# A change to a kernel

A Trainium2 kernel in raw Bass. Each change is traced through the code before it is run; then its result is given, and at the end why.

## The inputs

From the reference program:

~~~python
D_MODEL = 1024
BATCH = 1
SEQ = 512
DEPTH = 1
SSD_EXPAND = 2
D_INNER = SSD_EXPAND * D_MODEL
SSD_HEAD_DIM = 64
SSD_HEADS = D_INNER // SSD_HEAD_DIM
SSD_GROUPS = 8
SSD_STATE = 128
SSD_CONV = 5
SSD_CHUNK = 128
CONV_DIM = D_INNER + 2 * SSD_GROUPS * SSD_STATE
ATTN_HEAD_DIM = 64
ATTN_Q_HEADS = D_MODEL // ATTN_HEAD_DIM
ATTN_KV_HEADS = 4
ATTN_WIDTH = ATTN_Q_HEADS * ATTN_HEAD_DIM
KV_WIDTH = ATTN_KV_HEADS * ATTN_HEAD_DIM
WINDOW = 128
BLOCK = 128
N_BUCKETS = 32
MAX_DISTANCE = 128
D_FF = 4 * D_MODEL
EPS = 1e-6
IN_SPLITS = (D_INNER, CONV_DIM, 2 * SSD_HEADS, ATTN_WIDTH, KV_WIDTH, KV_WIDTH, 2 * D_MODEL)
N_IN = sum(IN_SPLITS)
N_MEM = 256
MIX_WIDTH = D_MODEL
M_HEADS = 4
M_WIDTH = MIX_WIDTH // 2
M_DV = M_WIDTH // M_HEADS
M_DK = M_DV // 2
CONV_K = 4
CHUNK = 64
F_BIAS_LO = 3.0
F_BIAS_HI = 6.0
A_HEADS = 4
A_DV = 128
A_WIDTH = A_HEADS * A_DV
Q_LORA = 256
KV_LORA = 128
NOPE_DIM = 128
ROPE_DIM = 64
A_QK = NOPE_DIM + ROPE_DIM
ROPE_THETA = 10000.0
X_HEADS = 4
def setup_inputs(seed=0):
    out = dict(first_inputs(seed))
    for name, value in second_inputs(seed + 1).items():
        if name != "x":
            out[name + "_2"] = value
    return out
def setup_inputs(seed=0):
    import zlib
    import numpy as np
    out = dict(_drawn_inputs(seed))
    spreads = {}
    factors = {'d_skip': 2.787,
     'attn_sink': 8.0,
     'norm_mix_g_2': 4.614,
     'conv_b_2': 7.895,
     'b_igate_2': 64.0,
     'm_out_g_2': 8.0,
     'cq_norm_g_2': 8.0,
     'ckv_norm_g_2': 6.325,
     'qk_norm_q_2': 8.0,
     'qk_norm_k_2': 8.0,
     'a_out_g_2': 7.409,
     'norm_x_g_2': 8.0,
     'norm_mem_g_2': 8.0,
     'xq_norm_g_2': 8.0,
     'xk_norm_g_2': 8.0,
     'norm_ffn_g_2': 4.51}
    for name, (base, spread) in spreads.items():
        noise = np.random.default_rng([zlib.crc32(name.encode()), seed]).standard_normal(out[name].shape)
        drawn = base * np.exp(spread * noise) if base else spread * noise
        out[name] = __import__('jax').numpy.asarray(drawn.astype(out[name].dtype))
    for name, factor in factors.items():
        out[name] = (out[name] * factor).astype(out[name].dtype)
    return out
~~~

## The kernel

This version passes the check below. Parts that the changes do not touch are left out, as marked.

~~~python
from contextlib import ExitStack
import numpy as np
import concourse.bass as bass
from concourse import mybir
F32 = mybir.dt.float32
F32R = mybir.dt.float32r
I32 = mybir.dt.int32
ALU = mybir.AluOpType
ACT = mybir.ActivationFunctionType
AX = mybir.AxisListType
P = 128
S = 512
T = S // P
D = 1024
DB = D // P
EPS = 1e-6
NEG = -1e30
D_INNER, GROUPS, STATE, HEADS, HD = 2048, 8, 128, 32, 64
R = HEADS // GROUPS
# ... lines 20 to 28 left out
BUCKETS, WINDOW = 32, 128
D_FF = 4 * D
M_HEADS, M_DV, M_DK = 4, 128, 64
CONV2 = 4
IF0, CQ0, CKV0, KR0, IN2 = 1536, 1544, 1800, 1928, 1992
A_HEADS, NOPE, ROPE, A_DV = 4, 128, 64, 128
A_QK = NOPE + ROPE
X_HEADS, X_HD, N_MEM = 4, 128, 256
ARENA = 10240
PIECES = 4
def build_program(nc, io, out):
    ctx = ExitStack()
    with ctx:
        def sb(name, shape, dt=F32):
            return ctx.enter_context(nc.sbuf_tensor(name, shape, dt))
        semaphores = {}
        def sem(name):
            if name not in semaphores:
                semaphores[name] = ctx.enter_context(nc.semaphore(name))
            return semaphores[name]
        raw = sb("w_raw", [P, 2, 2048])
        w_hi = sb("w_hi", [P, 2, 2048], F32R)
        w_lo = sb("w_lo", [P, 2, 2048], F32R)
        h_hi = sb("h_hi", [P, DB, S], F32R)
        h_lo = sb("h_lo", [P, DB, S], F32R)
        with nc.sbuf_tensor("a_free_hi", [P, 16, S], F32) as a_free_hi, nc.sbuf_tensor("a_free_lo", [P, 16, S], F32) as a_free_lo:
# ... lines 55 to 59 left out
        banks = [ctx.enter_context(nc.psum_tensor(f"bank{i}", [P, 512], F32)) for i in range(8)]
        ident = sb("ident", [P, P])
        m_le = sb("m_le", [P, P])
        m_ge = sb("m_ge", [P, P])
        m_gt = sb("m_gt", [P, P], F32R)
# ... lines 65 to 71 stand in the diff
        small = sb("small", [P, 128])
        ones = one[:].broadcast_to([P, P])
# ... lines 74 to 76 left out
        def A(off, n):
            return arena[:, off:off + n]
        xa = xT[:].rearrange("p b s -> p (b s)")
        col_at = {}
        col_loads = []
        ncol = 0
# ... lines 83 to 89 left out
        def colv(name, i=0, n=1, p0=0, p1=P):
            c = col_at[name] + i
            return cols[p0:p1, c:c + n]
# ... lines 93 to 115 left out
        column("ffn", blocks_of(io["norm_ffn_g_2"][0]), 8)
        column("qn", io["qk_norm_q_2"][:, 0:NOPE], 1)
# ... lines 118 to 126 stand in the diff
        col_at["d_skip"] = ncol
        wide_loads.append((ncol, 32, io["d_skip"][0]))
        ncol += 32
        col_at["dt_bias"] = ncol
        wide_loads.append((ncol, 64, io["dt_bias"][0].rearrange("d h -> (d h)")))
        ncol += 64
# ... lines 133 to 138 stand in the diff
        col_at["pos"] = ncol
        ncol += T
# ... lines 141 to 145 left out
        col_turned = sem("col_turned")
        def col_tile_rows(i):
# ... lines 148 to 154 stand in the diff
                mm = pe.transpose(bank[:, (i - first) * P:(i - first) * P + n], col_in[0:n, i, :], ident[0:n, 0:n])
            mm.then_inc(col_turned, 1)
# ... lines 157 to 162 left out
        def cols_sync(sp, loads, loaded):
# ... lines 164 to 171 stand in the diff
        class Linear:
            made = []
            panels = blocks = 0
# ... lines 175 to 180 stand in the diff
                Linear.made.append(self)
# ... lines 182 to 184 left out
        w_in2 = rows_of(io["w_in_2"][0])
        def column_panels(w, c0, n, width=256):
# ... lines 187 to 199 left out
        L_ssd = []
# ... lines 201 to 204 left out
        L_gate_ssd = Linear(4, DB, 256, [0, 128], column_panels(w_in, GATE0, 4))
# ... lines 206 to 219 left out
        def mlp_linears(w1, w2):
# ... lines 221 to 224 left out
                            tall(w2, half * 16, D)))
# ... lines 226 to 242 stand in the diff
        wo_x = rows_of(io["wo_x_2"][0])
        L_ox = Linear(2, 4, 512, [0, 128, 256, 384], column_panels(wo_x, 0, 2, 512))
        L_mlp.append(mlp_linears(io["w_ff1_2"][0], io["w_ff2_2"][0]))
        raw_landed = [sem("raw_landed0"), sem("raw_landed1")]
        split_hi = sem("split_hi")
        split_ready = sem("split_ready")
        acc_ready = sem("acc_ready")
        acc_free = sem("acc_free")
        const_loaded = sem("const_loaded")
# ... lines 252 to 261 left out
        def landed_at(panel):
            return 16 * sum(L.parts * len([i for i in range(L.n) if L.p0 + i <= panel and (panel - L.p0 - i) % 2 == 0])
                            for L in Linear.made)
        def last_block(panel):
            for L in Linear.made:
                if L.p0 <= panel < L.p0 + L.n:
                    return L.b0 + (panel - L.p0 + 1) * L.nb
            raise ValueError(panel)
# ... lines 270 to 276 left out
        def dve_link(ins):
            steps["dve"] += 1
            ins.then_inc(dve_steps, 1)
            nc.vector.wait_ge(dve_steps, steps["dve"])
        def counted(semaphore, before):
            return lambda k: (semaphore, before + k + 1)
        def pe_panel(pe, L, i, j0, X, koff=0, ntok=S, only=None, ready=None, ks=None):
# ... lines 284 to 306 left out
        def pe_panel_rows(pe, L, i, X, ready, koff=0):
# ... lines 308 to 313 left out
            for k in range(L.kb):
                pe.wait_ge(*ready(k))
                for blk, off in blocks:
                    c = k * L.w + off
                    wh, wl = w_hi[:, slot, c:c + P], w_lo[:, slot, c:c + P]
                    for n, (a, b) in enumerate(((wh, xh), (wh, xl), (wl, xh))):
                        mm = pe.matmul(banks[blk % 4][:], a, b[:, koff + k, :], start=(k == 0 and n == 0), stop=(k == L.kb - 1 and n == 2))
                    if k == L.kb - 1:
                        mm.then_inc(acc_ready, 1)
        def pe_panel_with_root(pe, L, i):
            pe_panel(pe, L, i, i, h_x, only=0)
            root_sum_pe(pe)
# ... lines 326 to 334 stand in the diff
                    continue
                blk = L.b0 + i * L.nb + j
                pe.wait_ge(acc_free, blk - 3)
# ... lines 338 to 346 stand in the diff
            body = 4 // L.nb if L.nb < 4 else 1
# ... lines 348 to 355 left out
        def acc(L, b, p0=0, p1=P, n=S):
            return banks[(L.b0 + b) % 4][p0:p1, 0:n]
        warmed = sem("warmed")
        preloads = {"n": 0}
        def preload(act, func):
            if preloads["n"]:
                act.wait_ge(warmed, preloads["n"])
            preloads["n"] += 1
            act.activation(warm[:], one[:], func).then_inc(warmed, 1)
        h_x = (h_hi, h_lo)
        a_x = (a_hi, a_lo)
# ... lines 367 to 369 left out
        def pe_to_features(pe, src, tiles, nb, ring=banks[4:8], ready=None, first=0):
# ... lines 371 to 380 left out
        def act_to_features(act, dst, d0, nb, gain, tiles, ring=banks[4:8], first=0):
            for b in range(first, nb):
                n = tp_n["act"]
                tp_n["act"] += 1
                act.wait_ge(tp_ready, n + 1)
                scale = gain(b) if gain else 1.0
                act.activation(dst[0][:, d0 + b, 0:tiles * P], ring[b % len(ring)][:, 0:tiles * P], ACT.Copy,
                               scale=scale).then_inc(tp_hi, 1)
        def dve_to_features(dve, dst, d0, nb, gain, tiles, ring=banks[4:8], first=0):
# ... lines 390 to 404 left out
        ss, var, rstd = small[:, 0:16], small[:, 16:32], small[:, 32:48]
        def act_row_stats(act, pieces, n, landed=None):
# ... lines 407 to 415 left out
        def dve_row_stats(dve, n, width, per=1):
# ... lines 417 to 430 left out
        nx_sq, nx_acc, nx_sum, nx_root, nx_hi, nx_lo, nx_add = (sem(f"nx_{k}") for k in ("sq", "acc", "sum", "root", "hi", "lo", "add"))
        NSQ, NACC = [A(8192, 512), A(8704, 512)], A(9216, 512)
        nx_inverse, nx_row, nx_post = sem("nx_diag"), sem("nx_row"), sem("nx_post")
        nstat, NROW = small[:, 104:104 + T], banks[5]
# ... lines 435 to 486 left out
        RROW = NORM_ROW["mix2"]
        def unscaled_act(act, gain, ready, dst=h_x, slow=False):
# ... lines 489 to 500 left out
        def unscaled_dve(dve, gain, b, dst=h_x):
# ... lines 502 to 630 left out
        def softplus_tail(dve, e, u, lnu, d1, m, out_lp):
            dve_link(dve.tensor_scalar(d1, u, -1.0, None, ALU.add))
            dve_link(dve.tensor_scalar(m, d1, 0.0, None, ALU.is_equal))
            dve_link(dve.tensor_tensor(d1, d1, m, ALU.add))
            dve_link(dve.reciprocal(d1, d1))
            dve_link(dve.tensor_tensor(d1, d1, lnu, ALU.mult))
            dve_link(dve.tensor_tensor(d1, d1, m, ALU.add))
            dve_link(dve.tensor_tensor(out_lp, d1, e, ALU.mult))
# ... lines 639 to 883 left out
        gn_sum, gn_mean, gn_sqrt, gn_root = (sem(f"gn_{k}") for k in ("sum", "mean", "sqrt", "root"))
# ... lines 885 to 924 left out
        def ssd_stage_pe(pe):
# ... lines 926 to 941 left out
            for b in range(6, DB):
# ... lines 943 to 954 stand in the diff
                conv_center_act(act, 0, b)
# ... lines 956 to 1438 left out
        def split_act(act, src, d, n=S):
            sp_n["act"] += 1
            act.activation(a_hi[:, d, 0:n], src, ACT.Copy).then_inc(sp_hi, 1)
        def split_dve(dve, src, d, n=S):
            sp_n["dve"] += 1
            dve.wait_ge(sp_hi, sp_n["dve"])
            dve.tensor_tensor(a_lo[:, d, 0:n], src, a_hi[:, d, 0:n].bitcast(F32), ALU.subtract).then_inc(sp_lo, 1)
        def flat(t, b0, n):
            return t[:, b0:b0 + n, :].rearrange("p b s -> p (b s)")
        QM = A(0, 1024).rearrange("p (b s) -> p b s", b=2)
# ... lines 1449 to 1455 stand in the diff
        GCOL = small[:, 72:88].rearrange("p (t h) -> p t h", t=T)
        NCOL = small[:, 88:104].rearrange("p (t h) -> p t h", t=T)
        EOFF = (0, 512, 896, 1152)
        EWS = [EW, flat(a_free_hi, 8, 3)]
# ... lines 1460 to 1464 left out
        CQT = A(7444, 1024).rearrange("p (t f) -> p t f", t=T)
        CKT = A(8468, 768).rearrange("p (t f) -> p t f", t=T)
# ... lines 1467 to 1469 left out
        QT = [flat(t, 0, 3)[:, 768 * i:768 * (i + 1)] for t in (a_free_hi, a_free_lo) for i in range(2)]
# ... lines 1471 to 1476 stand in the diff
        OA = A(0, 2048).rearrange("p (t f) -> p t f", t=T)
# ... lines 1478 to 1485 stand in the diff
            a, k, c = (A(2048 + 128 * i, 128) for i in range(3))
# ... lines 1487 to 1512 left out
        def rope_gains_pool(pool):
            pool.wait_ge(lt["sin"], 3)
            pool.wait_ge(gains_loaded, 32)
            for first, c_table, s_table in ((ROPE, AK, BK), (0, AQ, BQ)):
                g1, g2 = (m_ge[:, first + 32 * i:first + 32 * i + 32].unsqueeze(1).broadcast_to([P, T, 32]) for i in range(2))
                for dst, wave, gain in ((c_table[:, :, 0:32], COS, g1), (c_table[:, :, 32:64], COS, g2),
                                        (s_table[:, :, 0:32], SINM, g2), (s_table[:, :, 32:64], SINP, g1)):
                    pool.tensor_tensor(dst, wave, gain, ALU.mult).then_inc(lt["table"], 1)
        def rotate_dve(dve, x, other, c_table, s_table, outs):
            dve.tensor_tensor(other[:, :, 0:32], x[:, :, 32:64], s_table[:, :, 0:32], ALU.mult)
            dve_link(dve.tensor_tensor(other[:, :, 32:64], x[:, :, 0:32], s_table[:, :, 32:64], ALU.mult))
            dve_link(dve.tensor_tensor(x, x, c_table, ALU.mult))
            for o in outs:
                ins = dve.tensor_tensor(o, x, other, ALU.add)
            return ins
        def conv_dve2(dve):
            for b in range(5):
                if b < 4:
                    dst = RING[b % 2]
                    src = CONV_IN[b % 2]
                    dve.wait_ge(acc_ready, L_u.b0 + b + 1)
                    if b >= 2:
                        dve.wait_ge(sp_lo, b - 1)
                    dve.tensor_tensor(src, acc(L_u, b), RROW, ALU.mult).then_inc(acc_free, 1)
                    dve.wait_ge(acc_free, L_u.b0 + b + 1)
                    dve_link(dve.tensor_scalar(dst, src, colv(f"conv2_w{CONV2 - 1}", b), colv("conv_b2", b), ALU.mult, ALU.add))
                    for k in range(CONV2 - 1):
                        sh = CONV2 - 1 - k
                        ins = dve.scalar_tensor_tensor(dst[:, sh:S], src[:, 0:S - sh], colv(f"conv2_w{k}", b), dst[:, sh:S], ALU.mult, ALU.add)
                        if k < CONV2 - 2:
                            dve_link(ins)
                    ins.then_inc(ml["conv"], 1)
# ... lines 1545 to 1618 stand in the diff
        def q_block_act(act, i):
            t, j = i // 2, i % 2
            bank = acc(L_uq, i, 0, P, 384)
            act.wait_ge(acc_ready, L_uq.b0 + i + 1)
# ... lines 1623 to 1637 left out
            dve.tensor_reduce(lstat[:, c + 4:c + 6], sq[:, :, NOPE:A_QK], AX.X, ALU.add).then_inc(lt["red"], 1)
        def q_norm_dve(dve, t):
# ... lines 1640 to 1647 left out
            tables = (w[:, t:t + 1, :].broadcast_to([P, A_HEADS, ROPE]) for w in (AQ, BQ))
# ... lines 1649 to 1669 stand in the diff
        def k_norm_dve(dve):
            dve.wait_ge(lt["root"], T + 2)
# ... lines 1672 to 1675 left out
                dve.tensor_tensor(k, k, r, ALU.mult).then_inc(lt["kn"], 1)
# ... lines 1677 to 1705 left out
        def up_pe(pe, L, i, k0, width):
            t, j = i // 2, i % 2
            blk = L.b0 + i
            tok = slice(t * P, (t + 1) * P)
            pe.wait_ge(acc_free, blk - 3)
            for k in range(L.kb):
                c = k * L.w + j * width
                wh, wl = (w[:, L.p0 % 2, c:c + width] for w in (w_hi, w_lo))
                for n, (a, b) in enumerate(((a_hi, wh), (a_lo, wh), (a_hi, wl))):
                    mm = pe.matmul(banks[blk % 4][:, 0:width], a[:, k0 + k, tok], b, start=(k == 0 and n == 0), stop=(k == L.kb - 1 and n == 2))
            mm.then_inc(acc_ready, 1)
# ... lines 1717 to 1736 stand in the diff
            pe_to_features(pe, CKT, T, 1, banks[6:7])
            pe.wait_ge(lt["kr"], 1)
            for t in range(T):
                mm = pe.transpose(banks[7][:, t * P:(t + 1) * P], KR2[:, t, :], ident[:])
            mm.then_inc(lt["kr"], 1)
# ... lines 1742 to 1748 stand in the diff
            pe.wait_ge(split_ready, L_uq.p0 + 1)
# ... lines 1750 to 1752 left out
            pe.wait_ge(split_ready, L_ukv.p0 + 1)
            for i in range(2 * T):
                up_pe(pe, L_ukv, i, 10, 512)
# ... lines 1756 to 1765 stand in the diff
                for bs in range(T):
# ... lines 1767 to 1778 left out
                for bj in range(T):
# ... lines 1780 to 1786 left out
                    mm.then_inc(ml["num"], 1)
        def mlstm_bc_pe(pe, h):
            if h:
# ... lines 1790 to 1796 stand in the diff
            dve.tensor_tensor(MDIAG[h % 2].rearrange(blocks, t=T), banks[7][:].rearrange(blocks, t=T),
                              MMASK.unsqueeze(1).broadcast_to([P, T, P]), ALU.add).then_inc(ml["arg"], 1)
        def mlstm_exp_act(act, h):
            act.wait_ge(ml["arg"], h + 1)
            if h >= 2:
                act.wait_ge(ml["num"], 4 * (h - 1))
            for bs in range(T):
                c, n, g = EOFF[bs], S - bs * P, GCOL[:, bs, h:h + 1]
                ins = act.activation(EWS[h % 2][:, c:c + P], MDIAG[h % 2][:, bs * P:(bs + 1) * P], ACT.Exp, bias=g)
                if n > P:
# ... lines 1807 to 1829 stand in the diff
                    act.wait_ge(ml["pe"], 1)
                    act.activation(GCOL, banks[6][:, 0:16].rearrange("p (t h) -> p t h", t=T), ACT.Copy)
                    act.activation(NCOL, banks[6][:, 16:32].rearrange("p (t h) -> p t h", t=T), ACT.Copy).then_inc(ml["act"], 1)
                if i >= 3 and i % 2:
# ... lines 1834 to 1849 stand in the diff
                else:
# ... lines 1851 to 1855 left out
            act.drain().then_inc(ml["ss"], 1)
            act.wait_ge(ml["ss"], 1)
            act.activation(rstd[:, 0:16], ss[:, 0:16], ACT.Sqrt, scale=1.0 / M_DV, bias=eps_col).then_inc(ml["root"], 1)
        def mlstm_dve(dve):
# ... lines 1860 to 1867 stand in the diff
            for i in range(2 * T):
                q_sums_dve(dve, i)
                if i >= 3 and i % 2:
# ... lines 1871 to 1877 stand in the diff
            mlstm_arg_dve(dve, 0)
# ... lines 1879 to 1973 left out
        def sums_pe(pe, col, squares, p0=0, tiles=T):
# ... lines 1975 to 1988 left out
        def scale_dve(dve, n, outs, p0=0, tiles=T):
# ... lines 1990 to 1994 left out
        XVT = A(2048, 1024).rearrange("p (h s) -> p h s", h=4)
        XK = A(4096, 1024).rearrange("p (h s) -> p h s", h=4)
# ... lines 1997 to 2091 left out
        def _(sp):
            cols_sync(sp, first_cols, first_cols_loaded)
            for L in Linear.made:
# ... lines 2095 to 2097 left out
                def load(i, j0):
                    idx = L.p0 + i
                    slot = (L.p0 + j0) % 2
# ... lines 2101 to 2107 stand in the diff
                            n = L.w // 2
                            sp.dma_start(dst[:, :, half * n:(half + 1) * n], src).then_inc(raw_landed[slot], 16)
# ... lines 2110 to 2117 left out
        def _(pool):
# ... lines 2119 to 2133 left out
            def beside(panel):
                for make, g, c in masks_before.get(panel, ()):
                    make(pool, g, c)
                if panel == L_out2.p0:
                    memory_pool(pool)
# ... lines 2139 to 2145 stand in the diff
                    beside(idx)
                pool.wait_ge(raw_landed[slot], landed)
# ... lines 2148 to 2157 stand in the diff
                for k in range(PIECES):
                    part = slice(k * n, (k + 1) * n)
                    if not by_act:
                        pool.wait_ge(split_hi, high * PIECES + (k + 1))
                    ins = pool.tensor_tensor(w_lo[:, slot, part], raw[:, slot, part], w_hi[:, slot, part].bitcast(F32), ALU.subtract)
                ins.then_inc(split_ready, 1)
            for L in Linear.made:
                size = L.kb * L.w
                def split_panel(i):
                    idx = L.p0 + i
# ... lines 2168 to 2265 left out
    nb = BUCKETS // 2
# ... lines 2267 to 2274 left out
def kernel(**inputs):
# ... lines 2276 to 2278 left out
    arrays, io = {}, {}
    for name, a in {**inputs, **constants()}.items():
        a = np.ascontiguousarray(a)
        arrays[f"in_{name}"] = a
        io[name] = nc.dram_tensor(f"in_{name}", a.shape, mybir.dt.from_np(a.dtype), kind="ExternalInput").ap()
# ... lines 2284 to 2287 left out
~~~

## The check

Each version is built for the chip and then run in the instruction-level simulator with its race detector on. The run must end, and the outputs must be finite and agree with the reference within bounds. A version can fail by a data race, a semaphore race, a deadlock, NaN or inf, wrong values, a read of memory that it has not written, or a refusal by the build. The simulator fills memory that was never written with NaN and refuses most reads of bytes that still belong to an earlier tile. The race detector takes semaphore waits and drains, with what follows from them, as order. Queue order serves between TensorE's matmuls and transposes, except in the row-tile case below; on another engine it does not order a compute instruction's write after an earlier compute instruction's read, whatever the distance. It also counts as data races, when nothing orders them, two engines on one PSUM bank and 32-partition quadrant, reads included; two matmuls from different row tiles of one tiling mode into one bank and quadrant; and two Pool instructions in which different Q7 cores both read or both write the same 16 partitions, the cores being counted from each operand's start partition. A wait on an engine's compute instruction covers its earlier compute instructions. Most reads of SBUF or PSUM bytes last written under another tensor's name are refused, padding included.

## Change 1, to the kernel above

~~~diff
--- before.py
+++ after.py
@@ -65,7 +65,7 @@
         m_lt = sb("m_lt", [P, P], F32R)
         one = sb("one", [P, 1])
         cmask = sb("cmask", [P, S])
-        cols = sb("cols", [P, 620])
+        cols = sb("cols", [P, 624])
         table = sb("rel_table", [P, 16])
         warm = sb("warm", [P, 1])
         lstat = sb("latent_stats", [P, 64])
@@ -118,9 +118,6 @@
         column("kn", io["qk_norm_k_2"][:, 0:NOPE], 1)
         col_rows = ncol
         ncol = (ncol // P + 1) * P
-        col_at["ib"], col_at["fb"] = ncol, ncol + 1
-        part_loads = [(0, ncol, io["b_igate_2"].rearrange("o h -> h o")), (0, ncol + 1, io["b_fgate_2"].rearrange("o h -> h o"))]
-        ncol += 2
         col_at["sink"] = ncol
         wide_loads = [(ncol, 16, io["attn_sink"][0])]
         ncol += 16
@@ -133,6 +130,9 @@
         col_at["a_log"] = ncol
         wide_loads.append((ncol, 64, io["a_log"][0].rearrange("d h -> (d h)")))
         ncol += 64
+        col_at["if_bias"] = ncol
+        wide_loads += [(ncol, M_HEADS, io["b_igate_2"][0]), (ncol + M_HEADS, M_HEADS, io["b_fgate_2"][0])]
+        ncol += 2 * M_HEADS
         col_at["inv"] = ncol
         wide_loads.append((ncol, 32, io["rope_inv"]))
         ncol += 32
@@ -148,7 +148,7 @@
             return max(c + n for c, n, _ in col_loads if c // P == i) - i * P
         first_cols = [load for load in col_loads if load[0] < P]
         later_cols = [load for load in col_loads if load[0] >= P]
-        n_const_loads = len(later_cols) + len(part_loads) + len(wide_loads)
+        n_const_loads = len(later_cols) + len(wide_loads)
         def cols_pe(pe, first, last, bank):
             for i in range(first, last):
                 n = col_tile_rows(i)
@@ -164,8 +164,6 @@
             for c, n, ap in loads:
                 sp.dma_start(col_in[c % P:c % P + n, c // P, :], ap).then_inc(loaded, 16)
         def wide_sync(sp):
-            for p0, c, ap in part_loads:
-                sp.dma_start(cols[p0:p0 + ap.shape[0], c:c + 1], ap).then_inc(const_loaded, 16)
             for c, n, ap in wide_loads:
                 sp.dma_start(cols[:, c:c + n], ap.partition_broadcast(P)).then_inc(const_loaded, 16)
         first_cols_loaded, cols_ready = sem("first_cols_loaded"), sem("cols_ready")
@@ -175,6 +173,7 @@
             def __init__(self, n, kb, w, offs, src):
                 self.n, self.kb, self.w, self.offs, self.src = n, kb, w, offs, src
                 self.parts = 1
+                self.pieces = None
                 self.p0, self.b0, self.nb = Linear.panels, Linear.blocks, len(offs)
                 Linear.panels += n
                 Linear.blocks += n * len(offs)
@@ -226,17 +225,19 @@
             return out
         L_mlp = [mlp_linears(io["w_mlp_in"][0], io["w_mlp_out"][0])]
         L_u = Linear(2, DB, 256, [0, 128], column_panels(w_in2, 0, 2))
-        L_if = Linear(1, DB, P, [0], lambda i: [w_in2[:, :, c:c + 64] for c in (IF0, IF0 + M_HEADS)])
         L_cq = Linear(1, DB, 256, [0, 128], lambda i: w_in2[:, :, CQ0:CQ0 + 256])
-        L_ckv = Linear(1, DB, 192, [0, 64], lambda i: w_in2[:, :, CKV0:IN2])
-        L_qk = Linear(1, M_HEADS, P, [0] * M_HEADS, lambda i: [io[w][0].rearrange("h p e -> p h e") for w in ("wq_m_2", "wk_m_2")])
+        L_if = Linear(1, DB, P, [0], lambda i: w_in2[:, :, IF0:IF0 + P])
+        L_low = Linear(1, DB, 256, [0] * (T // 2 + M_HEADS), None)
+        LOW_W, QK0 = 192, DB * 192
+        L_low.parts = 3
+        L_low.pieces = [(0, DB, LOW_W, 0, LOW_W, w_in2[:, :, CKV0:IN2])]
+        for n, w in enumerate(("wq_m_2", "wk_m_2")):
+            L_low.pieces.append((QK0, M_HEADS, P, n * 64, 64, io[w][0].rearrange("h p e -> p h e")))
         L_v = Linear(2, DB, 256, [0, 128], column_panels(w_in2, 512, 2))
         L_uq = Linear(1, 2, 768, [0] * 2 * T, lambda i: rows_of(io["w_uq_2"][0]))
         L_gate_m = [Linear(1, DB, 256, [0, 128], column_panels(w_in2, 1024, 1))]
         L_ukv = Linear(1, 1, 1024, [0] * 2 * T, lambda i: rows_of(io["w_ukv_2"][0]))
         L_gate_m.append(Linear(1, DB, 256, [0, 128], column_panels(w_in2, 1280, 1)))
-        for L in (L_if, L_qk):
-            L.parts = 2
         L_out2 = full(io["w_out_2"][0], D)
         L_kvx = full(io["wkv_x_2"][0], D)
         L_qx = full(io["wq_x_2"][0], 512)
@@ -326,9 +327,10 @@
             pe_panel(pe, L, i, i, h_x, only=1, ks=range(0, 4))
             root_row_pe(pe)
             pe_panel(pe, L, i, i, h_x, only=1, ks=range(4, DB))
-        def pe_panel_tokens(pe, L, i, j0, X, only=None):
+        def pe_panel_tokens(pe, L, i, j0, X, only=None, width=None):
             xh, xl = X
             slot = (L.p0 + j0) % 2
+            width = width or L.w
             pe.wait_ge(split_ready, L.p0 + i + 1)
             for j in range(T // 2):
                 if only is not None and j != only:
@@ -338,9 +340,9 @@
                 for t in range(2):
                     tok = slice((2 * j + t) * P, (2 * j + t + 1) * P)
                     for k in range(L.kb):
-                        wh, wl = (w[:, slot, k * L.w:(k + 1) * L.w] for w in (w_hi, w_lo))
+                        wh, wl = (w[:, slot, k * width:(k + 1) * width] for w in (w_hi, w_lo))
                         for n, (a, b) in enumerate(((xh, wh), (xl, wh), (xh, wl))):
-                            mm = pe.matmul(banks[blk % 4][:, t * L.w:(t + 1) * L.w], a[:, k, tok], b,
+                            mm = pe.matmul(banks[blk % 4][:, t * width:(t + 1) * width], a[:, k, tok], b,
                                            start=(k == 0 and n == 0), stop=(k == L.kb - 1 and n == 2))
                 mm.then_inc(acc_ready, 1)
         def pe_linear(pe, L, X, koff=0, ntok=S, ready=None):
@@ -943,12 +945,12 @@
                 ssd_block_pe(pe, GROUPS, b)
             pe.wait_ge(y_done, 4 * GROUPS)
             gnorm_pe(pe, GROUPS - 1)
-        HIGH_FIRST, HIGH_END = L_ssd[1][1].p0, L_gate_ssd.p0
+        HIGH_BY_ACT = list(range(L_ssd[1][1].p0, L_gate_ssd.p0)) + [L_low.p0, L_v.p0, L_v.p0 + 1] + [L.p0 for L in L_gate_m]
         high_by_act = sem("high_by_act")
-        def split_high_act(act, L):
-            slot, size = L.p0 % 2, L.kb * L.w
-            act.wait_ge(raw_landed[slot], landed_at(L.p0))
-            act.wait_ge(acc_ready, last_block(L.p0 - 2))
+        def split_high_act(act, L, i=0):
+            slot, size = (L.p0 + i) % 2, L.kb * L.w
+            act.wait_ge(raw_landed[slot], landed_at(L.p0 + i))
+            act.wait_ge(acc_ready, last_block(L.p0 + i - 2))
             act.activation(w_hi[:, slot, 0:size], raw[:, slot, 0:size], ACT.Copy).then_inc(high_by_act, 1)
         def ssd_stage_act(act):
             for b in range(4):
@@ -1449,7 +1451,10 @@
         KM = A(1024, 1024).rearrange("p (b s) -> p b s", b=2)
         RING = [A(2048, 512), A(2560, 512)]
         EW = A(3072, 1280)
-        ROW = [r[0:4, :] for r in (a_free_hi[:, 12, :], a_free_hi[:, 15, :], EW[:, 0:512], A(4352, 512), EW[:, 512:1024], RING[0], RING[1])]
+        ROW = [r[0:4, :] for r in (EW[:, 0:512], A(4352, 512), EW[:, 512:1024], RING[0])]
+        GATE_ROWS = a_free_hi[0:2 * M_HEADS, 15, :]
+        GATES = A(9236, 32).rearrange("p (t g) -> p t g", t=T)
+        GATE_PARTS = [A(9268 + 16 * i, 16).rearrange("p (t h) -> p t h", t=T) for i in range(7)]
         VM = A(4864, T * 5 * 129).rearrange("p (t h f) -> p t h f", t=T, h=5)
         OM = A(7444, 2048).rearrange("p (t f) -> p t f", t=T)
         CONV_IN = [a_free_hi[:, 13, :], a_free_hi[:, 14, :]]
@@ -1471,6 +1476,7 @@
         RT = [A(3072 + 256 * t, 256) for t in range(T)]
         KT = [RING[0], RING[1], a_free_lo[:, 3, :], a_free_hi[:, 15, :]]
         SQUARES = [a_free_hi[:, 3, :], a_free_hi[:, 12, :]]
+        K_SQUARES = [a_free_hi[:, b, 256 * i:256 * (i + 1)].rearrange("p (h f) -> p h f", h=2) for b in (3, 12) for i in range(2)]
         VL = flat(a_free_lo, 11, 4).rearrange("p (h t f) -> p h t f", h=A_HEADS, t=T)
         QN, KN = a_free_hi[:, 4:8, :], a_free_lo[:, 4:8, :]
         QR, KR = a_free_hi[:, 13:15, :], a_free_lo[:, 15, :]
@@ -1478,8 +1484,8 @@
         free6 = [t[:, b, :] for t in (a_free_hi, a_free_lo) for b in (8, 9, 10)]
         AMEM = free6[0:4], free6[4:6]
         MEMB = A(2048, 2048)
-        ml = {k: sem("ms_" + k) for k in ("conv", "uc", "qk", "act", "dve", "pe", "arg", "exp", "w", "num", "out", "bc", "head", "ss", "root")}
-        lt = {k: sem("lt_" + k) for k in ("ang", "sin", "table", "ss", "root", "low", "kr", "red", "qn", "k", "kn", "turn", "kept")}
+        ml = {k: sem("ms_" + k) for k in ("gates", "rows", "conv", "uc", "qk", "act", "dve", "pe", "arg", "exp", "w", "num", "out", "bc", "head", "ss", "root")}
+        lt = {k: sem("lt_" + k) for k in ("ang", "sin", "table", "ss", "root", "inverse", "low", "kr", "red", "qn", "k", "kn", "turn", "kept")}
         la = {k: sem("la_" + k) for k in ("sq", "sum", "root", "inverse", "row", "out")}
         SUM_BANK, ROW_RING = banks[4], banks[5:8]
         def rope_tables_dve(dve):
@@ -1545,74 +1551,85 @@
                 if b:
                     dve.wait_ge(ml["uc"], b)
                     split_dve(dve, RING[(b - 1) % 2], b - 1)
-        def conv_act2(act):
-            for b in range(4):
-                act.wait_ge(ml["conv"], b + 1)
-                act.activation(RING[b % 2], RING[b % 2], ACT.Silu).then_inc(ml["uc"], 1)
-                act.wait_ge(ml["uc"], b + 1)
-                split_act(act, RING[b % 2], b)
-        def gates_in_dve(dve):
-            i_, f_ = ROW[0], ROW[1]
-            dve.wait_ge(acc_ready, L_if.b0 + 1)
-            dve_link(dve.tensor_tensor(i_, acc(L_if, 0, 0, 4), RROW[0:4], ALU.mult))
-            dve.tensor_tensor(f_, acc(L_if, 0, 64, 68), RROW[64:68], ALU.mult).then_inc(acc_free, 1)
-            dve_link(dve.tensor_scalar(i_, i_, colv("ib", 0, 1, 0, 4), None, ALU.add))
-            dve.wait_ge(acc_free, L_if.b0 + 1)
-            dve_link(dve.tensor_scalar(f_, f_, colv("fb", 0, 1, 0, 4), None, ALU.add))
+        def conv_act2(act, b):
+            act.wait_ge(ml["conv"], b + 1)
+            act.activation(RING[b % 2], RING[b % 2], ACT.Silu).then_inc(ml["uc"], 1)
+            act.wait_ge(ml["uc"], b + 1)
+            split_act(act, RING[b % 2], b)
+        def gates_in_act(act):
+            act.wait_ge(acc_ready, L_if.b0 + 1)
+            act.activation(GATE_ROWS, acc(L_if, 0, 0, 2 * M_HEADS), ACT.Copy).then_inc(acc_free, 1)
         def gates_dve(dve):
-            i_, f_, r2, r3, r4, r5, m = ROW
-            dve.scalar_tensor_tensor(r2, f_, -1.0, f_, ALU.mult, ALU.min).then_inc(ml["dve"], 1)
+            r2, e, u, lnu, d1, m, lf = GATE_PARTS
+            f = GATES[:, :, M_HEADS:2 * M_HEADS]
+            dve.wait_ge(ml["gates"], 1)
+            for t in range(T):
+                ins = dve.scalar_tensor_tensor(GATES[:, t, :], banks[4][:, 8 * t:8 * t + 8], nstat[:, t:t + 1], colv("if_bias", 0, 8), ALU.mult, ALU.add)
+            dve_link(ins)
+            dve.scalar_tensor_tensor(r2, f, -1.0, f, ALU.mult, ALU.min).then_inc(ml["dve"], 1)
             dve.wait_ge(ml["act"], 1)
-            dve.tensor_scalar(r4, r3, 1.0, None, ALU.add).then_inc(ml["dve"], 1)
+            dve.tensor_scalar(u, e, 1.0, None, ALU.add).then_inc(ml["dve"], 1)
             dve.wait_ge(ml["dve"], 2)
             dve.wait_ge(ml["act"], 2)
-            softplus_tail(dve, r3, r4, r5, r2, m, r3)
-            dve_link(dve.scalar_tensor_tensor(f_, f_, 0.0, r3, ALU.min, ALU.subtract))
+            softplus_tail(dve, e, u, lnu, d1, m, e)
+            dve.scalar_tensor_tensor(lf, f, 0.0, e, ALU.min, ALU.subtract).then_inc(ml["dve"], 1)
+        def gate_rows_dve(dve):
+            r2, r3, r4, r5 = ROW
+            dve.wait_ge(ml["rows"], 1)
             zero = cmask[0:4, 0:1].broadcast_to([4, S])
-            dve_link(dve.tensor_tensor_scan(r4, f_, zero, 0.0, ALU.add, ALU.add))
-            dve_link(dve.tensor_tensor(r2, i_, r4, ALU.subtract))
+            dve_link(dve.tensor_tensor_scan(r4, banks[5][0:4, :], zero, 0.0, ALU.add, ALU.add))
+            dve_link(dve.tensor_tensor(r2, banks[6][0:4, :], r4, ALU.subtract))
             dve_link(dve.tensor_tensor_scan(r3, r2, r2, 0.0, ALU.max, ALU.max))
             dve_link(dve.tensor_tensor(r5, r4, r3, ALU.add))
             dve_link(dve.tensor_scalar(r3, r3, -1.0, None, ALU.mult))
             dve.drain().then_inc(ml["dve"], 1)
         def gates_act(act):
+            r2, e, u, lnu = GATE_PARTS[0:4]
             act.wait_ge(ml["dve"], 1)
-            act.activation(ROW[3], ROW[2], ACT.Exp).then_inc(ml["act"], 1)
+            act.activation(e, r2, ACT.Exp).then_inc(ml["act"], 1)
             act.wait_ge(ml["dve"], 2)
-            act.activation(ROW[5], ROW[4], ACT.Ln).then_inc(ml["act"], 1)
-        def tokens_act(act, L, i, dst, func=ACT.Copy):
+            act.activation(lnu, u, ACT.Ln).then_inc(ml["act"], 1)
+        def tokens_act(act, L, i, dst, func=ACT.Copy, width=None, only=None):
+            width = width or L.w
             for j in range(T // 2):
+                if only is not None and j != only:
+                    continue
                 act.wait_ge(acc_ready, L.b0 + i * L.nb + j + 1)
                 for t in range(2):
                     row = 2 * j + t
                     out_ = dst(row)
-                    src = acc(L, i * L.nb + j)[:, t * L.w:(t + 1) * L.w]
+                    src = acc(L, i * L.nb + j)[:, t * width:(t + 1) * width]
                     if len(out_.shape) == 3:
                         src = src.rearrange("p (h f) -> p h f", h=out_.shape[1])
                     ins = act.activation(out_, src, func, scale=nstat[:, row:row + 1])
                 ins.then_inc(acc_free, 1)
-        def low_rank_act(act):
-            tokens_act(act, L_cq, 0, lambda t: CQT[:, t, :])
-            tokens_act(act, L_ckv, 0, lambda t: CKT[:, t, :])
-            act.wait_ge(acc_free, L_ckv.b0 + 2)
+        def cq_act(act, j):
+            tokens_act(act, L_cq, 0, lambda t: CQT[:, t, :], only=j)
+        def ckv_act(act, j):
+            tokens_act(act, L_low, 0, lambda t: CKT[:, t, :], width=LOW_W, only=j)
+        def low_rank_squares_act(act):
+            act.wait_ge(acc_free, L_low.b0 + 2)
             unused = flat(a_free_hi, 4, 4)
             for c, n, src in ((0, 256, CQT), (4, 128, CKT[:, :, 0:128]), (8, 64, CKT[:, :, 128:192])):
                 for t in range(T):
-                    w = 256 * (c + t)
-                    act.activation(unused[:, w // 2:w // 2 + n] if c else a_free_lo[:, 4 + t, 0:n], src[:, t, :], ACT.Square, accum_out=lstat[:, c + t:c + t + 1])
+                    w = 128 * (c + t)
+                    act.activation(unused[:, w:w + n] if c else a_free_lo[:, 4 + t, 0:n], src[:, t, :], ACT.Square, accum_out=lstat[:, c + t:c + t + 1])
             act.drain().then_inc(lt["ss"], 1)
             act.wait_ge(lt["ss"], 1)
             for c, n in ((0, 256), (4, 128), (8, 64)):
                 ins = act.activation(lstat[:, c:c + T], lstat[:, c:c + T], ACT.Sqrt, scale=1.0 / n, bias=eps_col)
             ins.then_inc(lt["root"], 1)
+        def low_rank_scale_act(act):
+            act.wait_ge(lt["inverse"], 1)
+            for t in range(T):
+                act.activation(CQT[:, t, :], CQT[:, t, :], ACT.Copy, scale=lstat[:, t:t + 1])
+            for t in range(T):
+                ins = act.activation(CKT[:, t, 0:128], CKT[:, t, 0:128], ACT.Copy, scale=lstat[:, 4 + t:5 + t])
+            ins.then_inc(lt["low"], 1)
         def low_rank_dve(dve):
             dve.wait_ge(lt["root"], 1)
-            dve_link(dve.reciprocal(lstat[:, 0:12], lstat[:, 0:12]))
-            for t in range(T):
-                dve.tensor_scalar(CQT[:, t, :], CQT[:, t, :], lstat[:, t:t + 1], None, ALU.mult)
-            for t in range(T):
-                ins = dve.tensor_scalar(CKT[:, t, 0:128], CKT[:, t, 0:128], lstat[:, 4 + t:5 + t], None, ALU.mult)
-            ins.then_inc(lt["low"], 1)
+            dve.reciprocal(lstat[:, 0:12], lstat[:, 0:12]).then_inc(lt["inverse"], 1)
+            dve.wait_ge(lt["inverse"], 1)
             dve_link(dve.tensor_tensor(KX, CKT[:, :, 128:192], lstat[:, 8:12].unsqueeze(2).broadcast_to([P, T, ROPE]), ALU.mult))
             dve.wait_ge(lt["table"], 8)
             rotate_dve(dve, KX, TURNED[1], AK, BK, [KR2[:, :, 0:64], KR2[:, :, 64:128]]).then_inc(lt["kr"], 1)
@@ -1649,21 +1666,17 @@
             rotate_dve(dve, TURNED[0], TURNED[1], *tables, [RT[t].rearrange("p (h f) -> p h f", h=A_HEADS)]).then_inc(lt["qn"], 1)
         def k_block_act(act, i):
             t, j = i // 2, i % 2
-            k = acc(L_ukv, i).rearrange("p (h f) -> p h f", h=2)[:, :, 0:NOPE]
+            kv = acc(L_ukv, i).rearrange("p (h f) -> p h f", h=2)
             act.wait_ge(acc_ready, L_ukv.b0 + i + 1)
-            act.activation(KT[t][:, j * 256:(j + 1) * 256].rearrange("p (h f) -> p h f", h=2), k, ACT.Copy)
-            act.wait_ge(lt["red"], 2 * T + i - 1)
-            act.activation(SQUARES[i % 2][:, 0:256].rearrange("p (h f) -> p h f", h=2), k, ACT.Square).then_inc(lt["k"], 1)
-        def v_block_dve(dve, i):
-            t, j = i // 2, i % 2
-            dve.wait_ge(lt["k"], i + 1)
-            v = acc(L_ukv, i).rearrange("p (h f) -> p h f", h=2)[:, :, NOPE:256]
-            dve.tensor_copy(VL[:, 2 * j:2 * j + 2, t, :], v).then_inc(acc_free, 1)
+            act.activation(KT[t][:, j * 256:(j + 1) * 256].rearrange("p (h f) -> p h f", h=2), kv[:, :, 0:NOPE], ACT.Copy)
+            act.activation(VL[:, 2 * j:2 * j + 2, t, :], kv[:, :, NOPE:256], ACT.Copy)
+            act.wait_ge(lt["red"], 2 * T + max(i - 3, 0))
+            act.activation(K_SQUARES[i % 4], kv[:, :, 0:NOPE], ACT.Square).then_inc(acc_free, 1)
         def k_sums_dve(dve, i):
             t, j = i // 2, i % 2
             c = 44 + 4 * t + 2 * j
-            sq = SQUARES[i % 2][:, 0:256].rearrange("p (h f) -> p h f", h=2)
-            dve.tensor_reduce(lstat[:, c:c + 2], sq, AX.X, ALU.add).then_inc(lt["red"], 1)
+            dve.wait_ge(acc_free, L_ukv.b0 + i + 1)
+            dve.tensor_reduce(lstat[:, c:c + 2], K_SQUARES[i % 4], AX.X, ALU.add).then_inc(lt["red"], 1)
         def k_root_act(act):
             act.wait_ge(lt["red"], 4 * T)
             act.activation(lstat[:, 44:60], lstat[:, 44:60], ACT.Sqrt, scale=1.0 / NOPE, bias=eps_col).then_inc(lt["root"], 1)
@@ -1717,20 +1730,31 @@
         def mlstm_pe(pe):
             pe_panel_rows(pe, L_u, 0, h_x, normed("mix2"))
             pe_panel_with_root(pe, L_u, 1)
+            pe_panel_tokens(pe, L_cq, 0, 0, h_x)
             pe_panel(pe, L_if, 0, 0, h_x)
-            pe_panel_tokens(pe, L_cq, 0, 0, h_x)
-            pe_panel_tokens(pe, L_ckv, 0, 0, h_x)
+            pe_panel_tokens(pe, L_low, 0, 0, h_x, only=0, width=LOW_W)
+            pe.wait_ge(acc_free, L_if.b0 + 1)
+            for t in range(T):
+                mm = pe.transpose(banks[4][:, 8 * t:8 * t + 8], GATE_ROWS[:, t * P:(t + 1) * P], ident[0:8, 0:8])
+            mm.then_inc(ml["gates"], 1)
+            pe_panel_tokens(pe, L_low, 0, 0, h_x, only=1, width=LOW_W)
             pe.wait_ge(sp_lo, 4)
-            pe.wait_ge(split_ready, L_qk.p0 + 1)
             for h in range(M_HEADS):
-                blk = L_qk.b0 + h
+                blk = L_low.b0 + T // 2 + h
                 pe.wait_ge(acc_free, blk - 3)
-                slot, c = L_qk.p0 % 2, h * P
+                slot, c = L_low.p0 % 2, QK0 + h * P
                 for n, (a, b) in enumerate(((w_hi, a_hi), (w_hi, a_lo), (w_lo, a_hi))):
                     mm = pe.matmul(banks[blk % 4][:], a[:, slot, c:c + P], b[:, h, :], start=(n == 0), stop=(n == 2))
                 mm.then_inc(acc_ready, 1)
-            pe_panel_tokens(pe, L_v, 0, 0, h_x)
+            pe_panel_tokens(pe, L_v, 0, 0, h_x, only=0)
+            pe.wait_ge(ml["dve"], 3)
+            for bank, part in ((banks[5], GATE_PARTS[6]), (banks[6], GATES[:, :, 0:M_HEADS])):
+                for t in range(T):
+                    mm = pe.transpose(bank[0:M_HEADS, t * P:(t + 1) * P], part[:, t, :], ident[:])
+            mm.then_inc(ml["rows"], 1)
+            pe_panel_tokens(pe, L_v, 0, 0, h_x, only=1)
             pe_panel_tokens(pe, L_v, 1, 1, h_x, only=0)
+            pe.wait_ge(ml["dve"], 4)
             pe.wait_ge(lt["low"], 1)
             low = tp_n["pe"]
             pe_to_features(pe, CQT, T, 2, banks[4:6])
@@ -1742,7 +1766,7 @@
             pe_panel_tokens(pe, L_v, 1, 1, h_x, only=1)
             pe.wait_ge(tp_free, low + 3)
             pe.wait_ge(ml["act"], 3)
-            for r, c in ((2, 0), (4, 16)):
+            for r, c in ((0, 0), (2, 16)):
                 for t in range(T):
                     mm = pe.transpose(banks[6][:, c + t * 4:c + t * 4 + 4], ROW[r][:, t * P:(t + 1) * P], ident[0:4, 0:4])
             mm.then_inc(ml["pe"], 1)
@@ -1756,10 +1780,11 @@
             pe.wait_ge(ml["act"], 4)
             for f in range(6):
                 turn_pe(pe, f)
-            pe_panel_tokens(pe, L_gate_m[1], 0, 0, h_x)
+            pe_panel_tokens(pe, L_gate_m[1], 0, 0, h_x, only=0)
+            mlstm_bc_pe(pe, 0)
+            pe_panel_tokens(pe, L_gate_m[1], 0, 0, h_x, only=1)
             for f in range(6, 10):
                 turn_pe(pe, f)
-            mlstm_bc_pe(pe, 0)
             pe.wait_ge(acc_free, L_gate_m[1].b0 + 2)
             for h in range(M_HEADS):
                 p0 = 64 * (h % 2)
@@ -1790,7 +1815,7 @@
                 pe.wait_ge(ml["exp"], 4 * h)
             else:
                 pe.wait_ge(lt["kept"], 4)
-            pe.matmul(banks[7][:], ident[0:4, h:h + 1].broadcast_to([4, P]), ROW[3], start=True, stop=True).then_inc(ml["bc"], 1)
+            pe.matmul(banks[7][:], ident[0:4, h:h + 1].broadcast_to([4, P]), ROW[1], start=True, stop=True).then_inc(ml["bc"], 1)
         def mlstm_arg_dve(dve, h):
             dve.wait_ge(ml["bc"], h + 1)
             blocks = "p (t f) -> p t f"
@@ -1807,23 +1832,38 @@
                     ins = act.activation(EWS[h % 2][:, c + P:c + n], banks[7][:, (bs + 1) * P:S], ACT.Exp, bias=g)
                 ins.then_inc(ml["exp"], 1)
         def mlstm_act(act):
-            conv_act2(act)
+            conv_act2(act, 0)
+            cq_act(act, 0)
+            conv_act2(act, 1)
+            cq_act(act, 1)
+            split_high_act(act, L_low)
+            conv_act2(act, 2)
+            gates_in_act(act)
+            split_high_act(act, L_v, 0)
+            ckv_act(act, 0)
+            conv_act2(act, 3)
             gates_act(act)
-            low_rank_act(act)
+            ckv_act(act, 1)
+            low_rank_squares_act(act)
             for h in range(M_HEADS):
-                act.wait_ge(acc_ready, L_qk.b0 + h + 1)
+                act.wait_ge(acc_ready, L_low.b0 + T // 2 + h + 1)
                 p0 = 64 * (h % 2)
-                act.activation(QM[p0:p0 + 64, h // 2, :], acc(L_qk, h, 0, 64), ACT.Copy)
-                act.activation(KM[p0:p0 + 64, h // 2, :], acc(L_qk, h, 64, P), ACT.Copy).then_inc(acc_free, 1)
+                act.activation(QM[p0:p0 + 64, h // 2, :], acc(L_low, T // 2 + h, 0, 64), ACT.Copy)
+                act.activation(KM[p0:p0 + 64, h // 2, :], acc(L_low, T // 2 + h, 64, P), ACT.Copy).then_inc(acc_free, 1)
+            split_high_act(act, L_v, 1)
+            low_rank_scale_act(act)
             for i in range(2):
-                if i:
-                    act_to_features(act, a_x, 8, 2, lambda b: colv("cq", b), T, banks[4:6])
-                    act_to_features(act, a_x, 10, 1, lambda b: colv("ckv"), T, banks[6:7])
-                    act.wait_ge(lt["kr"], 2)
-                    act.activation(KR, banks[7][:], ACT.Copy)
-                tokens_act(act, L_v, i, lambda t: VM[:, t, 2 * i + 1:2 * i + 3, 0:128])
-            act.wait_ge(ml["dve"], 3)
-            act.activation(ROW[4], ROW[5], ACT.Exp, scale=-1.0).then_inc(ml["act"], 1)
+                for j in range(2):
+                    if i and j:
+                        act_to_features(act, a_x, 8, 2, lambda b: colv("cq", b), T, banks[4:6])
+                        act_to_features(act, a_x, 10, 1, lambda b: colv("ckv"), T, banks[6:7])
+                        act.wait_ge(lt["kr"], 2)
+                        act.activation(KR, banks[7][:], ACT.Copy)
+                    tokens_act(act, L_v, i, lambda t: VM[:, t, 2 * i + 1:2 * i + 3, 0:128], only=j)
+                if i == 0:
+                    act.wait_ge(ml["dve"], 4)
+                    act.activation(ROW[2], ROW[3], ACT.Exp, scale=-1.0).then_inc(ml["act"], 1)
+            split_high_act(act, L_gate_m[0])
             for i in range(2 * T):
                 q_block_act(act, i)
                 if i == 0:
@@ -1834,16 +1874,19 @@
                     q_root_act(act, (i - 3) // 2)
             q_root_act(act, T - 1)
             tokens_act(act, L_gate_m[0], 0, lambda t: OM[:, t, 0:256], ACT.Sigmoid)
+            split_high_act(act, L_gate_m[1])
             for i in range(2 * T):
                 k_block_act(act, i)
             for f in range(6):
                 turned_act(act, f)
             k_root_act(act)
-            tokens_act(act, L_gate_m[1], 0, lambda t: OM[:, t, 256:512], ACT.Sigmoid)
+            tokens_act(act, L_gate_m[1], 0, lambda t: OM[:, t, 256:512], ACT.Sigmoid, only=0)
+            preload(act, ACT.Exp)
+            mlstm_exp_act(act, 0)
+            tokens_act(act, L_gate_m[1], 0, lambda t: OM[:, t, 256:512], ACT.Sigmoid, only=1)
             preload(act, ACT.Exp)
             for f in range(6, 10):
                 turned_act(act, f)
-            mlstm_exp_act(act, 0)
             for h in range(M_HEADS):
                 if h + 1 < M_HEADS:
                     mlstm_exp_act(act, h + 1)
@@ -1860,8 +1903,8 @@
             ones_v = VM[:, :, :, 128:129]
             dve.memset(ones_v, 1.0)
             conv_dve2(dve)
-            gates_in_dve(dve)
             gates_dve(dve)
+            gate_rows_dve(dve)
             low_rank_dve(dve)
             dve_to_features(dve, a_x, 8, 2, lambda b: colv("cq", b), T, banks[4:6])
             dve_to_features(dve, a_x, 10, 1, lambda b: colv("ckv"), T, banks[6:7])
@@ -1871,7 +1914,6 @@
                     q_norm_dve(dve, (i - 3) // 2)
             q_norm_dve(dve, T - 1)
             for i in range(2 * T):
-                v_block_dve(dve, i)
                 k_sums_dve(dve, i)
             k_norm_dve(dve)
             dve_link(dve.tensor_scalar(MMASK, m_gt[:].bitcast(F32), NEG, None, ALU.mult))
@@ -2101,7 +2143,11 @@
                     if not isinstance(idx, int) or idx >= 2:
                         sp.wait_ge(split_ready, idx - 1)
                     dst = raw[:, slot, 0:L.kb * L.w].rearrange("p (k n) -> p k n", k=L.kb)
-                    if L.parts == 1:
+                    if L.pieces:
+                        for at, k, width, c, n, src in L.pieces:
+                            part = raw[:, slot, at:at + k * width].rearrange("p (k n) -> p k n", k=k)[:, :, c:c + n]
+                            sp.dma_start(part, src).then_inc(raw_landed[slot], 16)
+                    elif L.parts == 1:
                         sp.dma_start(dst, L.src(i)).then_inc(raw_landed[slot], 16)
                     else:
                         for half, src in enumerate(L.src(i)):
@@ -2139,7 +2185,7 @@
                 for n, first in enumerate((L_mlp[0][0][0], L_u)):
                     if panel == first.p0 + 2:
                         post_pool(pool, n)
-                if panel == L_u.p0 + 2:
+                if panel == L_if.p0:
                     rope_gains_pool(pool)
             def split(idx, slot, size, landed, free):
                 if isinstance(idx, int):
@@ -2148,10 +2194,10 @@
                 if free is not None:
                     pool.wait_ge(acc_ready, free)
                 n = size // PIECES
-                by_act = isinstance(idx, int) and HIGH_FIRST <= idx < HIGH_END
+                by_act = idx in HIGH_BY_ACT if isinstance(idx, int) else False
                 if by_act:
-                    pool.wait_ge(high_by_act, idx - HIGH_FIRST + 1)
-                high = idx if isinstance(idx, int) and idx < HIGH_FIRST else idx - (HIGH_END - HIGH_FIRST)
+                    pool.wait_ge(high_by_act, HIGH_BY_ACT.index(idx) + 1)
+                high = idx - sum(p < (idx if isinstance(idx, int) else L.p0) for p in HIGH_BY_ACT)
                 for k in range(0 if by_act else PIECES):
                     part = slice(k * n, (k + 1) * n)
                     pool.tensor_tensor(w_hi[:, slot, part], raw[:, slot, part], one[:].broadcast_to([P, n]), ALU.mult).then_inc(split_hi, 1)
~~~

### Trace

1. Hunks in order.
- `cols` 620 to 624. `part_loads` go, and `if_bias` (8 wide columns) arrives.
- `Linear.pieces` is added. Linear order becomes `L_u, L_cq, L_if, L_low, L_v`. `L_low` has 2 token blocks plus 4 q/k blocks in one panel.
- `pe_panel_tokens` gets `width`. `HIGH_BY_ACT` becomes a list, and `split_high_act` gets an index.
- `ROW` shrinks to four rows. `GATE_ROWS`, `GATES`, `GATE_PARTS`, `K_SQUARES` and semaphores `gates`, `rows`, `inverse` are new.
- `conv_act2` takes one block. Gates are evacuated by ACT, turned through banks 4, 5, 6, and computed in token layout.
- Low-rank scaling and the V copy move to ACT.
- `mlstm_pe`, `mlstm_act` and `mlstm_dve` are reordered. The sync loads take pieces, and the Pool split uses list positions.

2. Columns. Two gate columns leave and eight arrive, a growth of 6 against 4 in the tensor. The exact old total lies in left-out lines, so the slack is not printed. `n_const_loads` drops `part_loads` and counts the two new wide loads, matching `wide_sync`.

3. `L_low` layout. `QK0 = 8*192 = 1536`, plus `4*128 = 512`, gives 2048, equal to `L.kb * L.w = 8*256`. Three pieces match `parts = 3`, so `landed_at` adds 48. The q piece fills columns 0:64 of each head and the k piece 64:128. PE reads `QK0 + h*P`, the same layout, in slot `L_low.p0 % 2`. Every byte of the panel is written.

4. `L_if` loads `IF0 : IF0+128` contiguously. Rows 0..3 are the input gate and 4..7 the forget gate. `GATE_ROWS` copies rows 0:8. The transposes give `banks[4][:, 8t:8t+8]`, and DVE scales by `nstat[:, t]` and adds the eight biases. The token-layout arithmetic is the former formula. ACT increments `acc_free` on the copy, and PE waits `acc_free >= L_if.b0 + 1` before transposing, which is meant to cover it.

5. Gate rows. `GATE_PARTS[6]` is lf and goes to bank 5; `GATES[:, :, 0:4]` goes to bank 6. The scan reads bank 5 and the subtraction bank 6, after `ml["rows"]`. `ROW` indices: old 2, 3, 4, 5 become 0, 1, 2, 3. The transposes `(0,0),(2,16)` and `ROW[1]` in the broadcast matmul follow that map. `GATES` starts at 9236, where `CKT` ends (8468+768), and the parts end at 9380. `OM` reaches 9492, but its upper half is written only after later `L_gate_m[1]` matmuls, behind the PE reads. Other arena views around 9236 are left out.

6. Split order. ACT splits `L_low`, `L_v` 0, `L_v` 1, gate 0, gate 1, in list order. `L_low` waits on `L_cq`'s last block, and `L_v` 0 on `L_if`'s, both issued by PE without needing the later ACT step. `L_v` 1 waits on all six `L_low` blocks. Their accumulators need at most `acc_free >= L_low.b0+2`, supplied by `ckv_act`. PE's `ml["dve"] 3` follows `gates_act`, which ACT issues earlier. No cycle appears.

7. `K_SQUARES` has four slots. For i=0..3 the wait is `2T`, for i=4 it is `2T+1` (k sum 0), for i=7 it is `2T+4` (sum 3). Each slot's reader is covered, and DVE reads after `acc_free, L_ukv.b0+i+1`.

8. The shared counter `acc_free`. Let u be `L_u.b0`. Blocks: u..u+3 conv (DVE evacuates), u+4, u+5 `L_cq` (ACT), u+6 `L_if` (ACT), u+7 on `L_low`. PE waits `pe.wait_ge(acc_free, blk - 3)`, which means "block blk-4 is evacuated" only if increments arrive in block order. Does the new ACT order keep that?
- ACT: `conv_act2(act, 0)` waits `ml["conv"] >= 1`, then `cq_act(act, 0)` waits `acc_ready >= u+5` and increments `acc_free`.
- `ml["conv"]` 1 is attached to the last op of DVE's trip b=0. Trip b=1 then reads `acc(L_u, 1)` and increments `acc_free`; that comes after it.
- PE block u+4 waits only `acc_free >= u+1`, i.e. conv block 0.
So the predecessors of the cq 0 increment contain DVE's block 0 but neither block 1, 2 nor 3. The removed `conv_act2` loop used to put all four `ml["conv"]` waits before any token evacuation by ACT.

9. Is there another edge closing this? The cq weights come through `split_ready`, whose Pool slot wait is `acc_ready` of the first `L_u` panel, a PE event. The body of `post_pool` is left out, but it is work for the norm and not shown waiting on conv evacuations. `RROW` readiness orders the start of conv trip 0, not the reading of block 1. `nstat` is likewise a norm value. No printed line orders DVE's block 1 read before ACT's cq 0 increment.

10. Run the numbers. After DVE block 0, `acc_free = u+1`. The second increment may be DVE's block 1 or ACT's cq 0. PE's wait for block u+5 is `acc_free >= u+2`: either meets it. DVE's own `dve.wait_ge(acc_free, L_u.b0 + b + 1)` at b=1 also asks u+2 and can be met by ACT's increment before its own `tensor_tensor` finished. For `L_if` (u+6) the wait is u+3, and blocks 0, 1 plus cq 0 meet it while block 2 stays unread. Block 2's trip starts only after trip 1's whole conv chain and `sp_lo`, so the window is wide.

11. Consequence on memory: block u+5 writes bank `(u+5)%4`, the bank of conv block 1, and u+6 the bank of block 2, all partitions. If the count is met by cq 0, PE writes against an unordered DVE read. The simulator's own timing may put DVE first, since cq 0 needs 48 matmuls, but timing is not an order. The same mixing continues with `cq_act(act, 1)`, which follows only `ml["conv"] >= 2`, and with `gates_in_act`, which follows `ml["conv"] >= 3` and so may precede nothing certain about block 3.

12. Weighing. The `L_low` layout, row indices and slot reuse close on printed lines. The counter does not: two engines increment `acc_free` without mutual order while PE and DVE wait on exact counts. The semaphore race exists on every schedule as a missing order and is met at the first cq/conv overlap. The bank data race is its consequence and ranks second. The forecast is a semaphore race on `acc_free`.

Verdict before the run: it fails with a semaphore race (chance of passing: 17 in 100).

### Result

The version failed with a semaphore race.

~~~text
SemaphoreRace: Activation (I-4222) increments semaphore 108:acc_free from 155 to 156 and is not ordered after DVE (I-7335)'s wait for it >= 155, which can be met by DVE (I-7333) (incremented it to 155) and also by this update: on hardware the wait may pass after either.
~~~

## Trying a fix

Steps 8 to 10 found it: DVE's I-7333 takes `acc_free` to 155, I-7335 waits for 155, and Activation's unordered I-4222, likely a `cq_act` increment, makes 156. ACT must follow all four conv evacuations; conv block 3's needs only `conv_act2` 0 and 1, so `acc_free` suffices there.

~~~diff
--- before.py
+++ after.py
@@ -1834,6 +1834,7 @@
         def mlstm_act(act):
             conv_act2(act, 0)
+            conv_act2(act, 1)
+            act.wait_ge(acc_free, L_u.b0 + 4)
             cq_act(act, 0)
-            conv_act2(act, 1)
             cq_act(act, 1)
             split_high_act(act, L_low)
~~~

Before ACT's first increment only DVE can bring `acc_free` to `L_u.b0 + 4`, so every later ACT increment follows the increments that the DVE and PE waits count. DVE's trip 3 needs `sp_lo >= 2`, which `conv_act2` 0 and 1 permit, so the wait ends. The remaining risk is a hidden fault: the early `mlstm_bc_pe(pe, 0)` puts bank 7 beside turns 6 to 9, whose banks are left out. Chance of passing: 66 in 100.

The patched version passed the check.

The pass confirms that the added wait closes the reported race, and the moved `conv_act2(act, 1)` lets that wait end; no second fault showed (the patched version was not run on a chip). It is a cure: the counted evacuations themselves are ordered. It gives up evacuating cq block 0 before ACT's conv block 1 and before DVE's last conv evacuation. The forecast's doubt about bank 7 rested on left-out lines; the check found no fault there.

## Why change 1 failed

A wait for at least a count does not tell whose increments made it. An increment that the wait did not count is safe when it is ordered after the wait, or after the increments that the wait counted. The rule comes from the race detector's message and its treatment of such waits. The earlier code met it for the conv evacuations by running all four conv blocks on ACT before any token evacuation, and for DVE's gate evacuation by running `gates_act` there too.

A chip can be harmed (not run). An early pass lets DVE read `src` with no completion wait, and the Vector engine page of the Trainium skill gives stale reads as measured in that case. It also lets PE overwrite an unread conv bank, where the PSUM page of the Trainium skill reports collisions.

The trace in hindsight. Steps 8 and 10 decided it, and both hold. Step 10's example is the DVE wait for u+2; the message does not say which trip's wait it reports. Recounted and correct: 48 matmuls for cq 0, `QK0` 1536, gate parts ending at 9380, the waits u+2 and u+3. Step 5 says wrongly that the other arena views around 9236 are left out: `NACC` is printed as `A(9216, 512)` and covers all of `GATES` and `GATE_PARTS`; only its uses are left out. Steps 2, 5 and 9 leaned on left-out lines (column total, uses of other arena views, `post_pool`). The patched version keeps the columns, gate layout, split order and square slots as the change made them, and the check found no fault in them. The bank hazard of step 11 is gone there, since all four conv reads precede ACT's first cq increment.

To carry over. When more than one engine raises a shared counter, list for each wait for at least a count every increment that could supply it, and check that each increment it does not count is ordered after that wait or after the increments it counts.
